# Two-layer forward pass with gated delta, latent attention and RWKV mixing

A Trainium2 kernel in raw Bass, and a series of changes to it. Each change is traced through the code, then its result is given.

The kernel runs one instruction block per engine and orders the blocks by named semaphores that are only counted upwards. PE multiplies into the eight banks of `PS`; ScalarE and VectorE read them into SBUF, the sync engine streams weights, and GpSimd slices heads and forms modulation sums. Four GDN pairs and eight RWKV pairs go through a software pipeline of `first_half` and `second_half`: while pair `m` walks its chunks, pair `m + 1` builds its inverse and pair `m + 2` is prepared, with projections of a later pair filled in between. Projections pass through banks 6 and 7, with `proj_out` reporting a write and `proj_act` reporting ScalarE's read. Reciprocal square roots are computed on ScalarE as `Ln` followed by `Exp`.

## The inputs

The reference program's inputs, by name, type and shape:

~~~text
x: float32 [1, 512, 1024]
c: float32 [1, 1024]
positions: int32 [1, 512]
w_mod: float32 [2, 1024, 6144]
b_mod: float32 [2, 6144]
w_in0: float32 [1, 1024, 2480]
gdn_conv_w: float32 [1, 4, 1536]
gdn_a_log: float32 [1, 8]
gdn_dt_bias: float32 [1, 8]
gdn_norm_gain: float32 [1, 64]
mla_q_norm_gain: float32 [1, 256]
mla_kv_norm_gain: float32 [1, 128]
mla_w_uq: float32 [1, 256, 768]
mla_w_ukv: float32 [1, 128, 1024]
mla_q_head_gain: float32 [1, 96]
mla_k_head_gain: float32 [1, 96]
w_out0: float32 [1, 1024, 1024]
rwkv_mu: float32 [1, 6, 1024]
rwkv_w_r: float32 [1, 1024, 1024]
rwkv_w_k: float32 [1, 1024, 1024]
rwkv_w_v: float32 [1, 1024, 1024]
rwkv_w_o: float32 [1, 1024, 1024]
rwkv_w0: float32 [1, 1024]
rwkv_w1: float32 [1, 1024, 64]
rwkv_w2: float32 [1, 64, 1024]
rwkv_a0: float32 [1, 1024]
rwkv_a1: float32 [1, 1024, 64]
rwkv_a2: float32 [1, 64, 1024]
rwkv_g1: float32 [1, 1024, 160]
rwkv_g2: float32 [1, 160, 1024]
rwkv_k_k: float32 [1, 1024]
rwkv_k_a: float32 [1, 1024]
rwkv_r_k: float32 [1, 16, 64]
rwkv_ln_gain: float32 [1, 1024]
rwkv_ln_bias: float32 [1, 1024]
w_up: float32 [2, 1024, 4096]
w_down: float32 [2, 4096, 1024]
~~~

## The kernel

This version passes the check below. Parts that the changes do not touch are left out, as marked.

~~~python
from contextlib import ExitStack
import concourse.bass as bass
from concourse import mybir
F32 = mybir.dt.float32
I32 = mybir.dt.int32
ALU = mybir.AluOpType
ACT = mybir.ActivationFunctionType
AX = mybir.AxisListType
P = 128
S = 512
D = 1024
KT = D // P
TT = S // P
C = 64
NCH = S // C
FF = 4096
FT = FF // P
GDN_W = 512
GDN_PAIRS = 4
RWKV_PAIRS = 8
HALVES = (slice(0, C), slice(C, P))
GATE_COL = 2048
DQ_COL, DKV_COL, KROPE_COL = 2064, 2320, 2448
REST = 2480 - GATE_COL
QK = 96
NOPE, ROPE, HALF = 64, 32, 16
LEVELS = 6
EPS, L2_EPS, GN_EPS = 1e-6, 1e-12, 64e-5
DECAY = 0.6065306597126334
LN_TABLE = "natural_log"
SUM_SLOTS = {False: [9], True: [3, 5, 6, 8]}
FILLS = [1] * 14
PREPS = {False: [2, 2, 2, 2, 2, 2, 2, 3, 3, 3, 3, 3, 3, 3], True: [1, 1, 0, 0, 1, 2, 1, 1, 1, 1, 2, 2, 2, 2]}
CONST_COLS = {}
_at = 0
for _name, _n in (("ident", P), ("ones", P), ("blk", P), ("istack", C), ("strictT", C), ("inclT", C),
                  ("level", LEVELS * C), ("level1T", C), ("causal", P), ("reset", S), ("invfreq", HALF),
                  ("headsel", GDN_PAIRS * P), ("eps", 4)):
    CONST_COLS[_name] = (_at, _n)
    _at += _n
NCONST = _at
T1 = {"mu": 0, "w0": 48, "a0": 56, "k_k": 64, "k_a": 72, "r_k": 80, "ln_g": 88, "ln_b": 96}
T1_ROWS = 104
T2 = {"conv": 0, "c": 48, "qng": 56, "kvng": 58, "gdng": 59}
T2_ROWS = 60
def build(nc, I, out):
    with ExitStack() as ctx:
        def sb(name, shape, dt=F32):
            return ctx.enter_context(nc.sbuf_tensor(name, shape, dt))
        def sem(name):
            return ctx.enter_context(nc.semaphore(name))
        PS = ctx.enter_context(nc.psum_tensor("PS", [P, 8, S], F32))
        cst = sb("cst", [P, NCONST])
        def cc(name):
            at, n = CONST_COLS[name]
            return cst[:, at:at + n]
        ident, ones, blk, istack = cc("ident"), cc("ones"), cc("blk"), cc("istack")
        strictT, inclT, level1T, causal, reset = cc("strictT"), cc("inclT"), cc("level1T"), cc("causal"), cc("reset")
        eps6, eps12, epsgn = (cc("eps")[:, j:j + 1] for j in range(3))
        def level(n):
            return cc("level")[:, (n - 1) * C:n * C]
        def over_chunks(mask, n=NCH):
            return mask.unsqueeze(1).broadcast_to([P, n, C])
        def chunks(x):
            return x.rearrange("p (c t) -> p c t", c=NCH)
        def tokens(x):
            return x.rearrange("p c t -> p (c t)")
        def bank(j):
            return PS[:, j, :].rearrange("p (c t) -> p c t", c=NCH)
        def blocks2(j):
            return PS[:, j:j + 2, :].rearrange("p b (c t) -> p (b c) t", c=4)
# ... lines 72 to 82 left out
        ARENA = 40400
# ... lines 84 to 107 left out
        EARLY_AT = cursor[0]
# ... lines 109 to 111 left out
        RB = [region(NCH, C) for _ in range(2)]
# ... lines 113 to 119 left out
        GROW_AT = cursor[0]
        ktok = [region(NCH, C) for _ in range(2)]
        RK = [region(NCH, C) for _ in range(2)]
        BROW_AT = cursor[0]
        bonus = [region(S) for _ in range(3)]
        post = region(S)
        Vs = [region(NCH, C) for _ in range(2)]
        dgate = region(NCH, C)
        PAIR_END = cursor[0]
# ... lines 129 to 167 left out
        WRING_AT = cursor[0]
# ... lines 169 to 171 left out
        MLP_AT = cursor[0]
# ... lines 173 to 203 left out
        btok_out, ktok_out, atok_out = sem("btok_out"), sem("ktok_out"), sem("atok_out")
        btok_ready, ktok_ready, atok_ready = sem("btok_ready"), sem("ktok_ready"), sem("atok_ready")
        wts_ready, query_ready = sem("wts_ready"), sem("query_ready")
        vs_out, vs_ready = sem("vs_out"), sem("vs_ready")
# ... lines 208 to 230 left out
            def __init__(self, eng, sem_):
                self.eng, self.sem, self.n, self.off = eng, sem_, 0, 0
            def __call__(self, ins):
                self.n += 1
                ins.then_inc(self.sem, 1)
                self.eng.wait_ge(self.sem, self.off + self.n)
            def tell(self, ins, sem_, value):
                ins.then_inc(sem_, 1)
                self.eng.wait_ge(sem_, value)
# ... lines 240 to 251 left out
        BLK = {"o0": 0, "up0": 4, "down0": 20, "o1": 36, "up1": 40, "down1": 56}
        TIL = {"o0": 0, "up0": 8, "down0": 40, "o1": 48, "up1": 56, "down1": 88}
        X_DONE = [None, 4 + 8, 4 + 48, 4 + 56]
        SHIFT, SCALE, GATE = (0, 24), (8, 32), (16, 40)
# ... lines 256 to 268 left out
        def _(sp):
            sp.dma_start(cst[:], I["const"][:, :]).then_inc(cst_landed, 16)
            def table(dst, src):
                sp.dma_start(dst, src).then_inc(tabs_landed, 16)
# ... lines 273 to 319 left out
            def view(w):
                return w.rearrange("(k p) n -> p k n", p=P)
# ... lines 322 to 328 left out
            wp = [view(I[n][0]) for n in ("rwkv_w_r", "rwkv_w_k", "rwkv_w_v")]
            with sp.Fori(0, RWKV_PAIRS) as i:
                for j in range(3):
                    sp.wait_ge(proj_out, i * 3 + 18 + j)
                    sp.dma_start(pw[:, j], wp[j][:, :, bass.ds(i * P, P)]).then_inc(pw_landed[j], 16)
                sp.wait_ge(low_out, i * 3 + 3)
                for dst, src in ((lw[0:64, 0, :], I["rwkv_w2"][0]), (lw[0:64, 1, :], I["rwkv_a2"][0]),
                                 (lw[:, 2, :], I["rwkv_g2"][0, 0:P]), (lw[0:32, 3, :], I["rwkv_g2"][0, P:160])):
                    sp.dma_start(dst, src[:, bass.ds(i * P, P)]).then_inc(lw_landed, 16)
            sp.wait_ge(mix_ready, GDN_PAIRS + RWKV_PAIRS)
            stream("o1", view(I["rwkv_w_o"][0]), 1)
            stream("up1", view(I["w_up"][1]), 1)
# ... lines 341 to 347 left out
        def _(pe):
            def mm(o, l, r, first=True, last=True):
                return pe.matmul(o, l, r, start=first, stop=last)
            def heads(o, l, r, c, first=True, last=True):
                for h in HALVES:
                    m = mm(o[h, c], l[h, c], r[h, c], first, last)
                return m
            def turned(o, src, by=None):
                for c in range(NCH):
                    for h in HALVES:
                        m = mm(o[h, c], src[h, c], istack[h] if by is None else by[h, c])
                return m
# ... lines 360 to 372 left out
            def mod_sums(acc, n, phase):
                pe.wait_ge(macc_ready, phase + 1)
                for j in range(n):
                    m = mm(PS[:, 7, j:j + 1], acc[:, j * P:(j + 1) * P], ones1[:])
                m.then_inc(mod_summed, 1)
            def norm_sums(idx):
                for k in range(KT):
                    pe.wait_ge(sq_ready, idx * KT + k + 1)
                    m = mm(PS[:, 6, :], ones, sq[:, k % 2], k == 0, k == KT - 1)
                    m.then_inc(sq_used, 1)
# ... lines 383 to 390 left out
            def projection(pair, j, src, landed, taken):
                for k in range(KT):
# ... lines 393 to 399 left out
                    yield
            def project(pair, base, srcs, js, first=False):
                rw = base > 0
                done = 20 + pair * 6 if rw else pair * 5
# ... lines 404 to 420 left out
            def outputs(n, rw):
# ... lines 422 to 424 left out
                for c in range(NCH):
                    for h in HALVES:
                        o = bank(4)[h, c]
                        mm(o, Hs[h, c], chunks(query_k[k])[h, c], True, False)
                        m = mm(o, U[h, c], RB[k][h, c], False, not rw)
                        if rw:
                            m = mm(o, Vs[k][h, c], RK[k][h, c], False, True)
                m.then_inc(y_out, 1)
            def post_sum(value, j, b):
                pe.wait_ge(post_sq, value)
                mm(PS[:, b, :], blk, sq[:, j]).then_inc(post_ss, 1)
            def level_steps(n, rw):
                q0, t0 = 5 * (n - 1), 6 * (n - 1)
                for lv in range(2, LEVELS + 1):
                    q = q0 + lv - 1
                    pe.wait_ge(xs_ready, q)
                    for c in range(NCH):
                        m = heads(bank(1), LTs, Xs, c)
                    m.then_inc(p_out, 1)
                    yield
                    pe.wait_ge(ps_ready, q)
                    pe.wait_ge(xt_ready, t0 + lv - 1)
                    if lv < LEVELS:
                        if lv == 2:
                            pe.wait_ge(atok_ready, n)
                        for c in range(NCH):
                            m = heads(bank(2), XTs, Pst, c)
                        m.then_inc(x_out, 1)
                    if lv == 2:
                        pe.wait_ge(btok_ready, n)
                    for c in range(NCH):
                        m = heads(bank(3), Pst, XTs, c)
                    m.then_inc(q_out, 1)
                    if lv == LEVELS and rw:
                        pe.wait_ge(rk_ready, n - GDN_PAIRS)
                        pe.wait_ge(vs_ready, n - GDN_PAIRS)
                        for c in range(NCH):
                            m = heads(bank(2), AKs, Vs[n % 2], c)
                        m.then_inc(akv_out, 1)
                    yield
            def walk_steps(n, rw):
                k = n % 2
                for c in range(NCH - 1):
                    d = PS[:, 0, (c % 2) * C:(c % 2 + 1) * C]
                    if c == 0:
                        pe.wait_ge(u0_ready, n)
                        if rw:
                            pe.wait_ge(ktok_ready, min(n + 1 - GDN_PAIRS, RWKV_PAIRS))
                    else:
                        pe.wait_ge(us_ready, 7 * (n - 1) + c)
                    if rw:
                        for h in HALVES:
                            mm(d[h], ktok[k][h, c], Vs[k][h, c], True, False)
                    for h in HALVES:
                        m = mm(d[h], btok[k][h, c], U[h, c], not rw, True)
                    m.then_inc(dh_out, 1)
                    yield
                    pe.wait_ge(hs_ready, 7 * (n - 1) + c + 1)
                    d = PS[:, 0, P + (c % 2) * C:P + (c % 2 + 1) * C]
                    for h in HALVES:
                        m = mm(d[h], WTs[h, c + 1], Hs[h, c + 1])
                    m.then_inc(w_out, 1)
                    yield
            def first_half(m, base, rw, count, sums, fill):
                n = m + base + 1
                walk = walk_steps(n, rw) if 0 <= m < count else iter(())
                level = level_steps(n + 1, rw) if 0 <= m + 1 < count else iter(())
                prepared = sums(m + 2) if 0 <= m + 2 < count else iter(())
                at = SUM_SLOTS[rw]
                for s in range(14):
                    next(walk, None)
                    if s == 0 and rw and 1 <= m <= count:
                        post_sum(4 + 2 * (m - 1) + 2, 1, 4)
                    if s < 10:
                        next(level, None)
                    if s == at[0] and m >= 1:
                        pe.wait_ge(mix_ready, n - 1)
                    for _ in range(at.count(s)):
                        next(prepared, None)
                    fill(FILLS[s])
                for _ in prepared:
                    pass
            def second_half(m, base, rw, count, fill):
                n = m + base + 1
                here, levelled, coming = 0 <= m < count, 0 <= m + 1 < count, 0 <= m + 2 < count
                if levelled:
                    pe.wait_ge(xt_ready, 6 * (n + 1))
                    pe.wait_ge(akv_ready, n + 1)
# ... lines 513 to 554 left out
            def pairs(count, base, rw, sums, srcs, between):
                late = (2,) if rw else (2, 3)
                products = project(0, base, srcs, range(len(srcs)), first=True)
                for _ in range(2 * KT):
                    next(products)
# ... lines 560 to 565 left out
                    def fill(k, source=early):
                        for _ in range(k):
                            next(source, None)
# ... lines 569 to 573 left out
            def gdn_sums(i):
                pe.wait_ge(head_sq, i * 2 + 2)
                for j in range(2):
                    m = mm(PS[:, 4 + j, :], blk, sq[:, j])
                m.then_inc(head_ss, 1)
                yield
            def spread_gates():
# ... lines 581 to 588 left out
                pe.wait_ge(gates_ready, 2)
            pairs(GDN_PAIRS, 0, False, gdn_sums, [hT] * 4, spread_gates)
            pe.wait_ge(mlaw_landed, 16)
            for j in range(3):
# ... lines 593 to 626 left out
            def scores(hd):
                pe.wait_ge(qkT_ready, hd)
                for t in range(TT):
                    mm(PS[:, 2 + t, 0:(t + 1) * P], qhT[0:QK, t * P:(t + 1) * P],
                       khT[0:QK, 0:(t + 1) * P]).then_inc(score_out, 1)
# ... lines 632 to 653 left out
            with pe.Fori(0, 3) as i:
                attend(i, False)
            attend(3, True)
            pe.wait_ge(o_ready, 8)
            def tile(j, src, first, last, base, slot, mt, ready):
# ... lines 659 to 698 left out
            def rwkv_sums(i):
# ... lines 700 to 703 left out
                pe.wait_ge(proj_act, 20 + i * 6 + 4)
                mm(PS[:, 4, :], lw[:, 2], lora[:, 2], True, False)
                mm(PS[:, 4, :], lw[0:32, 3], lora[0:32, 3], False, True).then_inc(low_out, 1)
                yield
                pe.wait_ge(head_sq, 8 + i * 2 + 1)
# ... lines 709 to 713 left out
                yield
            pairs(RWKV_PAIRS, GDN_PAIRS, True, rwkv_sums, [xr, xk, xv], lambda: None)
            stream("o1", hT, 4, 1)
            norm_sums(3)
# ... lines 718 to 730 left out
        def _(dve):
# ... lines 732 to 775 left out
            def norm(idx):
                half = idx % 2
                dve.wait_ge(rstd_ready, idx + 1)
                for k in range(KT):
                    do.tell(stt(hT[:, k], xT[:, k], modT[:, SCALE[half] + k:SCALE[half] + k + 1], rs[:, 0],
                                ALU.mult, ALU.mult), hx_ready, idx * KT + k + 1)
# ... lines 782 to 786 left out
            do(ts(rA, PS[0:8, 0, :], small8[:, 0:1], None, ALU.add))
            do.tell(stt(rE, rA, -1.0, rA, ALU.mult, ALU.min), rows_e, 1)
            dve.wait_ge(rows_l, 2)
            do(ts(rA, rA, 0.0, None, ALU.max))
# ... lines 791 to 819 left out
            def first_half(m, base, rw, count, prepare, settle):
                n = m + base + 1
                walk = state_steps(n) if 0 <= m < count else iter(())
                inverse = inverse_steps(n + 1, rw) if 0 <= m + 1 < count else iter(())
                steps = prepare(m + 2) if 0 <= m + 2 < count else iter(())
                for s in range(14):
                    next(walk, None)
                    if s < 10:
                        next(inverse, None)
                    if s == 2 and 1 <= m <= count:
                        settle(m - 1)
                    for _ in range(PREPS[rw][s]):
                        next(steps, None)
                for _ in steps:
                    pass
# ... lines 835 to 865 left out
            def pairs(count, base, rw, prepare, centre, settle):
                for m in range(-2, count):
                    first_half(m, base, rw, count, prepare, settle)
                    second_half(m, base, rw, count, centre)
                first_half(count, base, rw, count, prepare, settle)
            def silu(x, t):
                return stt(x, t, 1.0, x, ALU.add, ALU.mult)
            def gdn_prepare(i):
                n = i + 1
                z = zf[n % 3]
                for j, x in enumerate((qf, kf, vf)):
                    dve.wait_ge(proj_act, i * 5 + j + 1)
                    w = [t2T[:, tap * 12 + j * 4 + i:tap * 12 + j * 4 + i + 1] for tap in range(4)]
                    do(ts(x, cb[:, j, 0:S], w[0], None, ALU.mult))
                    yield
                    for tap in range(1, 3):
                        do(stt(x, cb[:, j, tap:tap + S], w[tap], x, ALU.mult, ALU.add))
                        yield
                    do.tell(stt(x, cb[:, j, 3:3 + S], w[3], x, ALU.mult, ALU.add), proj_vec, i * 3 + j + 1)
                    yield
                dve.wait_ge(proj_act, i * 5 + 5)
                do(silu(z, th))
                yield
                for j, (x, t) in enumerate(((qf, S1), (kf, S2), (vf, S3))):
                    dve.wait_ge(d_in, i * 3 + j + 1)
                    do.tell(silu(x, t), lat_taken, i * 3 + j + 1)
                    yield
                g, b = Grow[:, i], Brow[:, i]
                do(tt(chunks(tmp), chunks(g), over_chunks(istack), ALU.mult))
                do(dve.tensor_reduce(gcol, chunks(tmp), AX.X, ALU.add))
                yield
                do(tt(chunks(tmp), chunks(b), over_chunks(istack), ALU.mult))
                do(dve.tensor_reduce(bcol, chunks(tmp), AX.X, ALU.add))
                yield
                do(dve.tensor_copy(glast, chunks(g)[:, :, C - 1]))
                do(tt(chunks(S1), chunks(g), gcol.unsqueeze(2).broadcast_to([P, NCH, C]), ALU.subtract))
                yield
                do(ts(S1, S1, 0.0, None, ALU.min))
                do.tell(tt(chunks(S2), glast.unsqueeze(2).broadcast_to([P, NCH, C]), chunks(g), ALU.subtract),
                        d_exp, n)
                yield
                dve.wait_ge(head_rs, i * 2 + 2)
                do.tell(tt(kf, kf, rs[:, 1], ALU.mult), fm_ready, i * 3 + 1)
                yield
                do(stt(qf, qf, float(C) ** -0.5, rs[:, 0], ALU.mult, ALU.mult))
                yield
                dve.wait_ge(gates_ready, n + 2)
                do.tell(tt(tmp, kf, S2, ALU.mult), fm_ready, i * 3 + 2)
                yield
                do(dve.tensor_copy(R1[:, :, 1], chunks(qf)))
                yield
                do(tt(RT, qf, Gp, ALU.mult))
                yield
                do(stt(R1[:, :, 0], chunks(kf), -1.0, chunks(b), ALU.mult, ALU.mult))
                yield
                do.tell(tt(chunks(S3), R1[:, :, 0], chunks(Gp), ALU.mult), fm_ready, i * 3 + 3)
                yield
                do(tt(chunks(S2), chunks(S1), over_chunks(inclT), ALU.mult))
                yield
                do.tell(tt(chunks(S1), chunks(S1), over_chunks(strictT), ALU.mult), r1_ready, n)
            def gdn_settle(i):
                dve.wait_ge(post_rs, i + 1)
                do(tt(mix0[:, i], PS[:, 4, :], rs[:, 0], ALU.mult))
                do.tell(stt(mix0[:, i], mix0[:, i], t2T[:, 59:60], zf[(i + 1) % 3], ALU.mult, ALU.mult), mix_ready, i + 1)
            pairs(GDN_PAIRS, 0, False, gdn_prepare, lambda i: None, gdn_settle)
            TWO_PI = 6.283185307179586
            C1 = 6.28125
# ... lines 933 to 938 left out
            MAGIC = 12582912.0
# ... lines 940 to 945 left out
            do(ts(ang[:, :, 0], ang[:, :, 0], TWO_PI / 4, None, ALU.add))
            do(ts(ang, ang, 3.1415925, None, ALU.min))
            do.tell(ts(ang, ang, -3.1415925, None, ALU.max), ang_ready, 1)
            for j, x in enumerate((dq[:, 0], dq[:, 1], dkv)):
# ... lines 950 to 973 left out
            def softmax(at, hd):
# ... lines 975 to 981 left out
                for t in range(TT):
# ... lines 983 to 987 left out
                    else:
                        do(ins)
            def attend(i, last=False):
                for a in range(2):
                    hd = i * 2 + a + 1
# ... lines 993 to 998 left out
            do.loop(3, 30, attend)
            attend(3, True)
            def residual(name, n, gate):
                def body(i):
                    for j in range(4):
                        dve.wait_ge(tile_out, i * 4 + TIL[name] + j + 1)
                        x = xT[:, i * 4 + j]
                        do.tell(stt(x, PS[:, j, :], gate_cols[:, bass.ds(i * 4 + j, 1)], x, ALU.mult, ALU.add),
                                tile_taken, i * 4 + TIL[name] + j + 5)
# ... lines 1008 to 1039 left out
            def rwkv_prepare(i):
                n = i + GDN_PAIRS + 1
                kkc, kac, rkc = (t1T[:, T1[name] + i:T1[name] + i + 1] for name in ("k_k", "k_a", "r_k"))
                dve.wait_ge(proj_act, 20 + i * 6 + 2)
                do(ts(tmp, kf, kkc, None, ALU.mult))
                yield
                do.tell(tt(sq[:, 0], tmp, tmp, ALU.mult), head_sq, 8 + i * 2 + 1)
                yield
                dve.wait_ge(proj_act, 20 + i * 6 + 5)
                do(ts(S1, S1, -0.5 * DECAY, -0.5 * DECAY, ALU.mult, ALU.add))
                do(ts(S2, S2, 0.5, 0.5, ALU.mult, ALU.add))
                yield
                do(ts(th, S2, -1.0, kac, ALU.add, ALU.mult))
                yield
                do(stt(kf, th, 1.0, kf, ALU.add, ALU.mult))
                yield
                do.tell(stt(sq[:, 1], qf, rkc, kf, ALU.mult, ALU.mult), head_sq, 8 + i * 2 + 2)
                yield
                do(dve.tensor_tensor_scan(S3, reset, S1, 0.0, ALU.mult, ALU.add))
                yield
                do.tell(tt(S1, S3, S1, ALU.subtract), d_in, 12 + i + 1)
                yield
                dve.wait_ge(head_ss, 4 + i * 2 + 2)
                do.tell(tt(bonus[n % 3], PS[:, 4, :], vf, ALU.mult), bonus_used, i + 1)
                yield
                dve.wait_ge(head_rs, 8 + i + 1)
                do(tt(tmp, tmp, rs[:, 0], ALU.mult))
                yield
                do(tt(th, tmp, S2, ALU.mult))
                yield
                dve.wait_ge(gates_ready, GDN_PAIRS + 2 + i + 1)
                do(tt(dgate, over_chunks(istack), egC[n % 3].unsqueeze(2).broadcast_to([P, NCH, C]), ALU.mult))
                yield
                do.tell(tt(S2, th, RT, ALU.mult), fm_ready, 12 + i * 3 + 1)
                yield
                do(tt(R1[:, :, 1], chunks(qf), chunks(S3), ALU.mult))
                yield
                do.tell(tt(S3, kf, RT, ALU.mult), fm_ready, 12 + i * 3 + 2)
                yield
                do.tell(stt(R1[:, :, 0], chunks(tmp), -1.0, chunks(S1), ALU.mult, ALU.mult),
                        fm_ready, 12 + i * 3 + 3)
                do.tell(ts(spare[:, 0:1], egC[n % 3][:, 0:1], 1.0, None, ALU.mult), r1_ready, n)
            def rwkv_centre(i):
                dve.wait_ge(post_ss, 4 + i * 2 + 1)
                do(stt(post, PS[:, 5, :], -1.0 / C, sq[:, 0], ALU.mult, ALU.add))
                do.tell(tt(sq[:, 1], post, post, ALU.mult), post_sq, 4 + i * 2 + 2)
            def rwkv_settle(i):
                n = i + GDN_PAIRS + 1
                dve.wait_ge(post_rs, n)
                do(tt(post, post, rs[:, 1], ALU.mult))
                do(ts(post, post, t1T[:, T1["ln_g"] + i:T1["ln_g"] + i + 1], t1T[:, T1["ln_b"] + i:T1["ln_b"] + i + 1],
                      ALU.mult, ALU.add))
                do(tt(post, post, bonus[n % 3], ALU.add))
                do.tell(tt(hT[:, i], post, zf[n % 3], ALU.mult), mix_ready, n)
            pairs(RWKV_PAIRS, GDN_PAIRS, True, rwkv_prepare, rwkv_centre, rwkv_settle)
            residual("o1", KT, GATE[0])
            norm(3)
            relu2("up1")
            residual("down1", KT, GATE[1])
        @block.scalar
        def _(act):
            do = Steps(act, act_)
            fn = act.activation
            act.wait_ge(tabs_ready, 1)
            do.tell(fn(cond_t[:, 1], cond_t[:, 0], ACT.Tanh), cond_tanh, 1)
            for k in range(KT):
                act.wait_ge(x_T, k + 1)
                do.tell(fn(xT[:, k], PS[:, 4 + k % 2, :], ACT.Copy), x_ready, k + 1)
            def rsqrt(o, ps, scale, eps, sem_, value):
                do(fn(o, ps, ACT.Ln, scale=scale, bias=eps))
                do.tell(fn(o, o, ACT.Exp, scale=-0.5), sem_, value)
            def norm(idx):
                act.preload_act_table_set(LN_TABLE)
                for k in range(KT):
                    if idx:
                        act.wait_ge(tile_taken, X_DONE[idx] - KT + k + 1)
                    if k >= 2:
                        act.wait_ge(sq_used, idx * KT + k - 1)
                    do.tell(fn(sq[:, k % 2], xT[:, k], ACT.Square), sq_ready, idx * KT + k + 1)
                act.wait_ge(sq_used, idx * KT + KT)
                rsqrt(rs[:, 0], PS[:, 6, :], 1.0 / D, eps6, rstd_ready, idx + 1)
                for k in range(KT):
                    act.wait_ge(hx_ready, idx * KT + k + 1)
                    at = SHIFT[idx % 2] + k
                    do.tell(fn(hT[:, k], hT[:, k], ACT.Identity, bias=modT[:, at:at + 1]), h_ready, idx * KT + k + 1)
            norm(0)
            act.wait_ge(rows_e, 1)
            do(fn(rE, rE, ACT.Exp))
            do(fn(small8[:, 2:3], small8[:, 1:2], ACT.Exp))
            do.tell(fn(rE, rE, ACT.Ln, bias=one[0:8]), rows_l, 1)
            do.tell(fn(rB, PS[0:8, 1, :], ACT.Tanh, scale=0.5), rows_l, 2)
            for p in range(GDN_PAIRS):
                act.wait_ge(rows_bc, 2 if p == GDN_PAIRS - 1 else 1)
                ins = fn(Grow[:, p], PS[:, 2 * (p % 3), :], ACT.Copy)
                do(ins)
                ins = fn(Brow[:, p], PS[:, 2 * (p % 3) + 1, :], ACT.Copy)
                if p in (0, GDN_PAIRS - 1):
                    do.tell(ins, gates_ready, 1 if p == 0 else 2)
                else:
                    do(ins)
            def first_half(m, base, rw, count, copies, prepare, settle):
                n = m + base + 1
                if 0 <= m + 2 < count:
                    copies(m + 2, 2)
                if 1 <= m <= count:
                    act.preload_act_table_set(LN_TABLE)
                    settle(m - 1)
                if 0 <= m + 2 < count:
                    prepare(m + 2)
                if 0 <= m + 1 < count and rw:
                    act.wait_ge(akv_out, n + 1 - GDN_PAIRS)
                    do.tell(fn(AKV, bank(2), ACT.Copy), akv_ready, n + 1)
            def second_half(m, base, rw, count, copies, square):
                n = m + base + 1
                here, levelled, coming = 0 <= m < count, 0 <= m + 1 < count, 0 <= m + 2 < count
                r, k = n + 2, (n + 2) % 2
                if 0 <= m + 3 < count:
                    copies(m + 3, 0)
                    copies(m + 3, 1)
                if here:
                    act.wait_ge(y_out, n)
                    square(m)
                if levelled:
                    act.wait_ge(wt_out, n + 1)
                    do.tell(fn(WTs, bank(5), ACT.Copy), wts_ready, n + 1)
                if coming:
                    act.wait_ge(r1_ready, r)
                    do.tell(fn(chunks(query_k[k]), R1[:, :, 1] if rw else chunks(RT), ACT.Copy), query_ready, r)
                if levelled:
                    act.wait_ge(u0_out, n + 1)
                    do.tell(fn(U, bank(0), ACT.Copy), u0_ready, n + 1)
                if coming:
                    if rw:
                        act.wait_ge(vs_out, r)
                        do.tell(fn(Vs[k], bank(2), ACT.Copy), vs_ready, r - GDN_PAIRS)
                    act.wait_ge(btok_out, r)
                    do.tell(fn(btok[k], bank(3), ACT.Copy), btok_ready, r)
                    if rw:
                        act.wait_ge(ktok_out, r - GDN_PAIRS)
                        do.tell(fn(ktok[k], bank(0), ACT.Copy), ktok_ready, r - GDN_PAIRS)
                    act.wait_ge(atok_out, r)
                    do.tell(fn(atok, bank(2), ACT.Copy), atok_ready, r)
            def pairs(count, base, rw, copies, prepare, square, settle):
                copies(0, 0)
                copies(0, 1)
                for m in range(-2, count):
                    first_half(m, base, rw, count, copies, prepare, settle)
                    second_half(m, base, rw, count, copies, square)
                first_half(count, base, rw, count, copies, prepare, settle)
            def gdn_copy(pair_, j):
                act.wait_ge(proj_out, pair_ * 4 + j + 5)
                do.tell(fn(cb[:, j, 3:3 + S], PS[:, 6 + j % 2, :], ACT.Copy), proj_act, pair_ * 5 + j + 1)
            def gdn_prepare(i):
                z = zf[(i + 1) % 3]
                if i >= 3:
                    act.wait_ge(mix_ready, i - 2)
                act.wait_ge(proj_out, i * 4 + 8)
                do.tell(fn(z, PS[:, 7, :], ACT.Copy, scale=0.5), proj_act, i * 5 + 4)
                do.tell(fn(th, PS[:, 7, :], ACT.Tanh, scale=0.5), proj_act, i * 5 + 5)
                for j, (x, t) in enumerate(((qf, S1), (kf, S2), (vf, S3))):
                    act.wait_ge(proj_vec, i * 3 + j + 1)
                    do.tell(fn(t, x, ACT.Tanh), d_in, i * 3 + j + 1)
                for j, x in enumerate((qf, kf)):
                    act.wait_ge(lat_taken, i * 3 + j + 1)
                    do.tell(fn(sq[:, j], x, ACT.Square), head_sq, i * 2 + j + 1)
                act.preload_act_table_set(LN_TABLE)
                act.wait_ge(head_ss, i + 1)
                for j in range(2):
                    do(fn(rs[:, j], PS[:, 4 + j, :], ACT.Ln, bias=eps12))
                for j in range(2):
                    do.tell(fn(rs[:, j], rs[:, j], ACT.Exp, scale=-0.5), head_rs, i * 2 + j + 1)
                act.wait_ge(d_exp, i + 1)
                do(fn(S1, S1, ACT.Exp))
                do(fn(S2, S2, ACT.Exp))
                do(fn(egC[(i + 1) % 3], glast, ACT.Exp))
                do.tell(fn(Gp, Grow[:, i], ACT.Exp), gates_ready, i + 3)
            def gdn_square(i):
                do.tell(fn(sq[:, 0], PS[:, 4, :], ACT.Square), post_sq, i + 1)
            def gdn_settle(i):
                act.wait_ge(post_ss, i + 1)
                rsqrt(rs[:, 0], PS[:, 5, :], 1.0 / C, eps6, post_rs, i + 1)
            act.wait_ge(cb_zeroed, 1)
            pairs(GDN_PAIRS, 0, False, gdn_copy, gdn_prepare, gdn_square, gdn_settle)
            act.wait_ge(ang_ready, 1)
            do.tell(fn(trig, ang, ACT.Sin), trig_ready, 1)
            for j, x in enumerate((dq[:, 0], dq[:, 1], dkv)):
                act.wait_ge(lat_taken, 12 + j + 1)
                if j == 2:
                    act.wait_ge(lat_ss, 1)
                do.tell(fn(sq[:, j % 2], x, ACT.Square), lat_sq, j + 1)
            act.preload_act_table_set(LN_TABLE)
            act.wait_ge(lat_ss, 2)
            rsqrt(rs[:, 0], PS[:, 5, :], 1.0 / 256, eps6, lat_rs, 1)
            act.wait_ge(lat_ss, 3)
            rsqrt(rs[:, 1], PS[:, 6, :], 1.0 / 128, eps6, lat_rs, 2)
            for t in range(TT):
                act.wait_ge(tok_proj, t + 1)
                for j in range(2):
                    do(fn(qall[:, t, j * 4:j * 4 + 4], PS[:, j, 0:384].rearrange("p (h d) -> p h d", h=4), ACT.Copy))
                kv = [PS[:, 2 + j, :].rearrange("p (h d) -> p h d", h=4) for j in range(2)]
                for j in range(2):
                    do(fn(kall[:, t, j * 4:j * 4 + 4, 0:NOPE], kv[j][:, :, 0:NOPE], ACT.Copy))
                    ins = fn(vall[:, t, j * 4:j * 4 + 4], kv[j][:, :, NOPE:P], ACT.Copy)
                    if j == 0:
                        do(ins)
                do.tell(ins, tok_copied, t + 1)
            act.preload_act_table_set(LN_TABLE)
            act.wait_ge(ssh_ready, 1)
            do(fn(ssh, ssh, ACT.Ln, scale=1.0 / QK, bias=eps6))
            do.tell(fn(ssh, ssh, ACT.Exp, scale=-0.5), rsh_ready, 1)
            def copy_qk(hd):
                act.wait_ge(qkT_out, hd)
                do(fn(qhT[0:QK], PS[0:QK, 0, :], ACT.Copy))
                do.tell(fn(khT[0:QK], PS[0:QK, 1, :], ACT.Copy), qkT_ready, hd)
            def exponentials(at):
                for t in range(TT):
                    act.wait_ge(max_ready, at + t + 1)
                    do.tell(fn(prob[:, t, 0:(t + 1) * P], PS[:, 2 + t, 0:(t + 1) * P], ACT.Exp,
                               bias=negm[:, t:t + 1], scale=float(QK) ** -0.5, accum_out=den[:, t:t + 1]),
                            exp_ready, at + t + 1)
            def attend(i, last=False):
                for a in range(2):
                    hd = i * 2 + a + 1
                    follow = not (last and a == 1)
                    if follow:
                        copy_qk(hd + 1)
                    act.wait_ge(pT_out, hd)
                    for kt in range(TT):
                        ins = fn(probT[:, kt, kt * P:S], PS[:, 2 + kt, kt * P:S], ACT.Copy)
                        if kt < TT - 1:
                            do(ins)
                    do.tell(ins, pT_ready, hd)
                    if follow:
                        exponentials(i * 8 + a * 4 + 4)
            copy_qk(1)
            exponentials(0)
            do.loop(3, 8, attend)
            attend(3, True)
            norm(1)
            norm(2)
            for j, (m_, f) in enumerate(((64, ACT.Tanh), (64, ACT.Copy), (P, ACT.Tanh), (32, ACT.Tanh))):
                act.wait_ge(lora_out, j + 1)
                ins = fn(lora[0:m_, j], PS[0:m_, j, :], f, scale=0.5 if j >= 2 else 1.0)
                if j < 2:
                    do.tell(ins, lora_ready, j + 1)
                else:
                    do.tell(ins, proj_vec, 12 + j - 1)
            def rwkv_copy(pair_, j):
                act.wait_ge(proj_out, 20 + pair_ * 3 + j + 1)
                if pair_:
                    act.wait_ge(r1_ready, pair_ + GDN_PAIRS)
                if pair_ and j == 2:
                    act.wait_ge(vs_out, pair_ + GDN_PAIRS)
                do.tell(fn((qf, kf, vf)[j], PS[:, 6 + j % 2, :], ACT.Copy), proj_act, 20 + pair_ * 6 + j + 1)
            def rwkv_prepare(i):
                n = i + GDN_PAIRS + 1
                w0c, a0c = (t1T[:, T1[name] + i:T1[name] + i + 1] for name in ("w0", "a0"))
                act.wait_ge(low_out, i * 3 + 4)
                do.tell(fn(S1, PS[:, 4, :], ACT.Tanh, scale=0.5, bias=w0c), proj_act, 20 + i * 6 + 4)
                act.wait_ge(low_out, i * 3 + 5)
                do.tell(fn(S2, PS[:, 5, :], ACT.Tanh, scale=0.5, bias=a0c), proj_act, 20 + i * 6 + 5)
                if i >= 3:
                    act.wait_ge(mix_ready, n - 3)
                act.wait_ge(low_out, i * 3 + 6)
                do.tell(fn(zf[n % 3], PS[:, 4, :], ACT.Copy), proj_act, 20 + i * 6 + 6)
                act.preload_act_table_set(LN_TABLE)
                act.wait_ge(head_ss, 4 + i * 2 + 1)
                rsqrt(rs[:, 0], PS[:, 5, :], 1.0, eps12, head_rs, 8 + i + 1)
                act.wait_ge(d_in, 12 + i + 1)
                do(fn(RT, S3, ACT.Exp, scale=-1.0))
                do(fn(egC[n % 3], chunks(S3)[:, :, C - 1], ACT.Exp))
                do(fn(S3, S3, ACT.Exp))
                do.tell(fn(S1, S1, ACT.Exp), gates_ready, GDN_PAIRS + 2 + i + 1)
            def rwkv_settle(i):
                act.wait_ge(post_ss, 4 + i * 2 + 2)
                rsqrt(rs[:, 1], PS[:, 4, :], 1.0 / C, epsgn, post_rs, i + GDN_PAIRS + 1)
            pairs(RWKV_PAIRS, GDN_PAIRS, True, rwkv_copy, rwkv_prepare, lambda i: None, rwkv_settle)
            norm(3)
            for q in range(2 * TT):
                t, hf = divmod(q, 2)
                act.wait_ge(xo_T, q + 1)
                if t >= 2:
                    act.wait_ge(out_landed[t % 2], 16)
                do.tell(fn(xout[:, t % 2, hf * S:(hf + 1) * S], PS[:, q % 2, :], ACT.Copy), xo_ready, q + 1)
        @block.gpsimd
        def _(pool):
            do = Steps(pool, pool_)
            def copy(dst, src):
                pool.wait_ge(cst_landed, 16)
                return pool.tensor_copy(dst, src)
            pool.wait_ge(gates_ready, 2)
            def modulation(wm, i, blocks, first, ring, acc, fills, width):
                step = blocks * width
                def fetch(b):
                    col = bass.ds(i * step + first + b * width, width)
                    pool.dma_start(ring[:, b % 2], wm[:, :, col]).then_inc(pmw_landed[b % 2], 16)
                fetch(0)
                fetch(1)
                for b in range(blocks):
                    pool.wait_ge(pmw_landed[b % 2], i * (8 * blocks) + 16 * (fills + b // 2 + 1))
                    w = ring[:, b % 2]
# ... lines 1341 to 1346 left out
            def view(layer):
                return I["w_mod"][layer].rearrange("(k p) n -> p k n", p=P)
# ... lines 1349 to 1353 left out
            def slices(hd, slot):
                do(copy(qh, qall[:, :, hd - 1]))
                do(copy(kh, kall[:, :, hd - 1]))
                do.tell(copy(vh[slot], vall[:, :, hd - 1]), hslice, hd)
            def next_slices(i, last=False):
                for a in range(2):
                    hd = i * 2 + a + 1
                    if not (last and a == 1):
                        pool.wait_ge(qkT_out, hd)
                        pool.wait_ge(o_out, hd)
                        slices(hd + 1, 1 - a)
            slices(1, 0)
            do.loop(3, 4, next_slices)
            next_slices(3, True)
            pool.wait_ge(mod_ready, 2)
            pool.wait_ge(tile_taken, 4 + 8)
            do.loop(6, 16, lambda i: modulation(view(1), i, 4, 0, mwring1, macc1, 16, 256))
            do.tell(pool.memset(mwring1[:, 0, 0], 0.0), macc_ready, 3)
def constants():
    import numpy as np
    t = np.zeros((P, NCONST), np.float32)
    def put(name, a):
        at, n = CONST_COLS[name]
        t[:a.shape[0], at:at + n] = a
# ... lines 1378 to 1384 left out
    def doubling(r, c, n):
        return (r >> n == c >> n) & ((r >> (n - 1)) % 2 == 1) & ((c >> (n - 1)) % 2 == 0)
# ... lines 1387 to 1390 left out
    put("reset", np.tile((np.arange(S) % C != 0).astype(np.float32), (P, 1)))
    put("invfreq", np.tile(np.float32(10000.0) ** (-np.arange(0, ROPE, 2, dtype=np.float32) / ROPE), (P, 1)))
# ... lines 1393 to 1396 left out
    put("eps", np.tile(np.array([EPS, L2_EPS, GN_EPS, 1.0]), (P, 1)))
    return t
def kernel(**inputs):
# ... lines 1400 to 1402 left out
    from concourse.bass_utils import run_bass_kernel_spmd as _run
    nc = _bacc.Bacc("TRN2", target_bir_lowering=False, num_devices=1)
    arrays, args = {}, {}
    for name, a in dict(inputs, const=constants()).items():
        a = _np.ascontiguousarray(a)
        arrays[f"in_{name}_dram"] = a
        args[name] = nc.dram_tensor(f"in_{name}_dram", a.shape, _mybir.dt.from_np(a.dtype), kind="ExternalInput").ap()
    out = nc.dram_tensor("out_0_dram", (1, S, D), F32, kind="ExternalOutput").ap()
# ... lines 1411 to 1414 left out
~~~

## The check

Each version is built for the chip and then run in the instruction-level simulator with its race detector on. The run must end, and the outputs must be finite and agree with the reference within bounds. A version can fail by a data race (a PSUM bank conflict among them), a semaphore race, a deadlock, NaN or inf, wrong values, a read of memory that it has not written, or a refusal by the build. The simulator fills memory that was never written with NaN and refuses most reads of bytes that still belong to an earlier tile.

## Change 1, to the kernel above

~~~diff
--- before.py
+++ after.py
@@ -1109,7 +1109,6 @@
                 do(fn(o, ps, ACT.Ln, scale=scale, bias=eps))
                 do.tell(fn(o, o, ACT.Exp, scale=-0.5), sem_, value)
             def norm(idx):
-                act.preload_act_table_set(LN_TABLE)
                 for k in range(KT):
                     if idx:
                         act.wait_ge(tile_taken, X_DONE[idx] - KT + k + 1)
@@ -1139,10 +1138,7 @@
                     do(ins)
             def first_half(m, base, rw, count, copies, prepare, settle):
                 n = m + base + 1
-                if 0 <= m + 2 < count:
-                    copies(m + 2, 2)
                 if 1 <= m <= count:
-                    act.preload_act_table_set(LN_TABLE)
                     settle(m - 1)
                 if 0 <= m + 2 < count:
                     prepare(m + 2)
@@ -1190,6 +1186,7 @@
                 act.wait_ge(proj_out, pair_ * 4 + j + 5)
                 do.tell(fn(cb[:, j, 3:3 + S], PS[:, 6 + j % 2, :], ACT.Copy), proj_act, pair_ * 5 + j + 1)
             def gdn_prepare(i):
+                gdn_copy(i, 2)
                 z = zf[(i + 1) % 3]
                 if i >= 3:
                     act.wait_ge(mix_ready, i - 2)
@@ -1202,7 +1199,6 @@
                 for j, x in enumerate((qf, kf)):
                     act.wait_ge(lat_taken, i * 3 + j + 1)
                     do.tell(fn(sq[:, j], x, ACT.Square), head_sq, i * 2 + j + 1)
-                act.preload_act_table_set(LN_TABLE)
                 act.wait_ge(head_ss, i + 1)
                 for j in range(2):
                     do(fn(rs[:, j], PS[:, 4 + j, :], ACT.Ln, bias=eps12))
@@ -1227,7 +1223,6 @@
                 if j == 2:
                     act.wait_ge(lat_ss, 1)
                 do.tell(fn(sq[:, j % 2], x, ACT.Square), lat_sq, j + 1)
-            act.preload_act_table_set(LN_TABLE)
             act.wait_ge(lat_ss, 2)
             rsqrt(rs[:, 0], PS[:, 5, :], 1.0 / 256, eps6, lat_rs, 1)
             act.wait_ge(lat_ss, 3)
@@ -1243,7 +1238,6 @@
                     if j == 0:
                         do(ins)
                 do.tell(ins, tok_copied, t + 1)
-            act.preload_act_table_set(LN_TABLE)
             act.wait_ge(ssh_ready, 1)
             do(fn(ssh, ssh, ACT.Ln, scale=1.0 / QK, bias=eps6))
             do.tell(fn(ssh, ssh, ACT.Exp, scale=-0.5), rsh_ready, 1)
@@ -1294,6 +1288,7 @@
             def rwkv_prepare(i):
                 n = i + GDN_PAIRS + 1
                 w0c, a0c = (t1T[:, T1[name] + i:T1[name] + i + 1] for name in ("w0", "a0"))
+                rwkv_copy(i, 2)
                 act.wait_ge(low_out, i * 3 + 4)
                 do.tell(fn(S1, PS[:, 4, :], ACT.Tanh, scale=0.5, bias=w0c), proj_act, 20 + i * 6 + 4)
                 act.wait_ge(low_out, i * 3 + 5)
@@ -1302,7 +1297,6 @@
                     act.wait_ge(mix_ready, n - 3)
                 act.wait_ge(low_out, i * 3 + 6)
                 do.tell(fn(zf[n % 3], PS[:, 4, :], ACT.Copy), proj_act, 20 + i * 6 + 6)
-                act.preload_act_table_set(LN_TABLE)
                 act.wait_ge(head_ss, 4 + i * 2 + 1)
                 rsqrt(rs[:, 0], PS[:, 5, :], 1.0, eps12, head_rs, 8 + i + 1)
                 act.wait_ge(d_in, 12 + i + 1)
~~~

The change deletes every `act.preload_act_table_set(LN_TABLE)` call and moves the third copy of each pair from ScalarE's `first_half` into `gdn_prepare` and `rwkv_prepare`, after `settle`. Two things are to be checked: whether `settle` can complete its `post_ss` wait without anything that depends on the moved copy's `proj_act` increment, and whether every `Ln` and `Exp` still runs with its table set active.

ScalarE's `first_half` now runs `settle(m - 1)`, then `prepare(m + 2)`, which opens with the third copy. For RWKV, `settle` needs `post_ss` at `4 + i * 2 + 2`. PE issues that `post_sum` at slot 0, ahead of `fill(FILLS[s])`, and its `post_sq` comes from `rwkv_centre` in VectorE's preceding `second_half`. PE's `first_half` issues no `post_sum` for GDN; that sum waits for `post_sq` from `gdn_square` of the preceding `second_half`. VectorE reaches its own `settle` at slot 2 after four GDN or two RWKV preparation steps, which need `proj_act` only to `i * 5 + 1` or `20 + i * 6 + 2`, the first copy or the first two. None of these preparation steps needs the third copy, and ScalarE's `settle` does not wait for VectorE's. The order 0, 1, 2 of the copies remains, so each pair still raises `proj_act` by five or six.

The deleted calls stand outside `do` and `do.tell`, so no count changes. The Trainium skill, "ScalarE: Activation LUTs", states that a compiler pass puts a table load before each activation that needs one. Each `Ln` and `Exp` still has a load that covers it.

Verdict: it passes the check.

Result: the version passed the check.

## Change 2, to the kernel above

~~~diff
--- before.py
+++ after.py
@@ -1190,6 +1190,7 @@
                 act.wait_ge(proj_out, pair_ * 4 + j + 5)
                 do.tell(fn(cb[:, j, 3:3 + S], PS[:, 6 + j % 2, :], ACT.Copy), proj_act, pair_ * 5 + j + 1)
             def gdn_prepare(i):
+                gdn_copy(i, 2)
                 z = zf[(i + 1) % 3]
                 if i >= 3:
                     act.wait_ge(mix_ready, i - 2)
~~~

The change adds a call `gdn_copy(i, 2)` at the start of ScalarE's `gdn_prepare`. Two things are to be checked: whether `proj_act` receives exactly the five increments per pair that waits such as `i * 5 + 5` count on, and whether bank 6 of `PS` holds the third projection of pair `i`, with no other writer, at each read by `gdn_copy(i, 2)`.

The waits count five increments per pair: three `gdn_copy` calls, the copy into `z` at `i * 5 + 4`, and the Tanh into `th` at `i * 5 + 5`. `first_half` still calls `copies(m + 2, 2)`, so for pair 0 the copies reach 3, the added call makes 4, `z` 5 and `th` 6. VectorE's `dve.wait_ge(proj_act, i * 5 + 5)` then passes with the Tanh into `th` still open. That fault is met later, because the added copy is issued ahead of both activations.

`gdn_copy` reads bank `6 + j % 2`, so copies 0 and 2 share bank 6. At `m = -2`, `copies(0, 2)` waits for `proj_out` at 7, reads bank 6 and raises `proj_act` to 3, which reports the bank as read. The next data there is projection 0 of pair 1, which PE writes through `fill`. The added `gdn_copy(0, 2)` waits again only for 7, already reached, and signals nothing before its read. PE's write and ScalarE's read of bank 6 are unordered on all 128 partitions. The Trainium skill, "PSUM — Partial Sum Buffer", makes such an overlap a collision, so this is a data race.

Verdict: it fails with a data race.

Result: the version failed with a data race.

~~~text
PsumBankConflict: PSUM bank conflict (core 0): Activation READ(PS) and the earlier PE WRITE(PS) both use PSUM bank 6, partitions 0-31, and nothing orders them: the earlier instruction is PE instruction #118 and engine Activation is only synchronized with PE instructions through #108. Two engines may not access one 2048-byte PSUM bank within the same 32-partition quadrant at the same time, reads included and whether or not their bytes overlap (here partitions 0-127 on PE and 0-127 on Activation): the bank is one single-ported RAM per partition and the hardware does not arbitrate. On trn2 the NEFF runs to completion and NRT reports TRAINIUM_NC_ERROR_TYPE_PSUM_COLLISION (NRT_EXEC_COMPLETED_WITH_ERR, code 1004), a colliding read can return corrupted data and a colliding Activation or DVE write is mostly dropped; measured for every pairing of a PE write, an Activation read or write and a DVE read or write in one block, clean across quadrants and across banks. Order the two with a semaphore wait, or put them on different banks. (neuron-cc's scheduler fences such pairs, in a pass concourse does not run; Tile serializes the accesses to each PSUM bank.)
[cut]
~~~

## Change 3, to the kernel above

~~~diff
--- before.py
+++ after.py
@@ -1109,7 +1109,6 @@
                 do(fn(o, ps, ACT.Ln, scale=scale, bias=eps))
                 do.tell(fn(o, o, ACT.Exp, scale=-0.5), sem_, value)
             def norm(idx):
-                act.preload_act_table_set(LN_TABLE)
                 for k in range(KT):
                     if idx:
                         act.wait_ge(tile_taken, X_DONE[idx] - KT + k + 1)
@@ -1227,7 +1226,6 @@
                 if j == 2:
                     act.wait_ge(lat_ss, 1)
                 do.tell(fn(sq[:, j % 2], x, ACT.Square), lat_sq, j + 1)
-            act.preload_act_table_set(LN_TABLE)
             act.wait_ge(lat_ss, 2)
             rsqrt(rs[:, 0], PS[:, 5, :], 1.0 / 256, eps6, lat_rs, 1)
             act.wait_ge(lat_ss, 3)
@@ -1243,7 +1241,6 @@
                     if j == 0:
                         do(ins)
                 do.tell(ins, tok_copied, t + 1)
-            act.preload_act_table_set(LN_TABLE)
             act.wait_ge(ssh_ready, 1)
             do(fn(ssh, ssh, ACT.Ln, scale=1.0 / QK, bias=eps6))
             do.tell(fn(ssh, ssh, ACT.Exp, scale=-0.5), rsh_ready, 1)
~~~

The change deletes three `act.preload_act_table_set(LN_TABLE)` calls: in `norm`, before the `lat_rs` normalisations, and before the `Ln` on `ssh`. Two things are to be checked: whether `Ln` and `Exp` at these places run with a table set that contains them, and whether `Exp` in `exponentials` finds its table set active on every pass of `do.loop(3, 8, attend)`.

At all three places the arithmetic is `Ln` with a scale and bias, then `Exp` with scale -0.5: on bank 6 in `norm`, on banks 5 and 6 for `lat_rs`, and on `ssh`. Each deleted call names a table set and no tensor. It stands outside `do` and `do.tell`, so neither `act_` nor any named semaphore loses a count. The Trainium skill, "ScalarE activation tables: per-element evaluation and per-set limits", says that the compiler back end places the table loads per block. A load is put before every activation that needs one, so every `Ln` and `Exp` has a load that covers it.

In the loop, `attend` issues `Copy` in `copy_qk` and into `probT`, and `Exp` in `exponentials`. `Copy` belongs to every set, so `Exp` alone decides the table. The loop held no preload before the change either. One pass makes eight `do` calls, one per `copy_qk` and three for `probT`, twice; this matches `do.loop(3, 8, attend)`, and none is removed.

Verdict: it passes the check.

Result: the version passed the check.
